# A change to a kernel

A Trainium2 kernel in raw Bass. Each change is traced through the code before it is run; then its result is given, and at the end why.

## The inputs

From the reference program:

~~~python
D_MODEL = 1024
BATCH = 1
SEQ = 256
DEPTH = 2
GRID_W = 64
CTX_LEN = 256
N_MOD = 9
D_FF = 2816
RMS_EPS = 1e-6
NEG_INF = -1e30
ROPE_THETA = 10000.0
N_MIX_GROUPS = 4
GROUP_W = D_MODEL // N_MIX_GROUPS
MIX_W = N_MIX_GROUPS * GROUP_W
MLA_HEADS = 4
MLA_NOPE = 64
MLA_ROPE = 32
MLA_V = GROUP_W // MLA_HEADS
MLA_Q_LORA = 256
MLA_KV_LORA = 128
MLA_QBLK = 128
NAT_HEADS = 4
NAT_HD = GROUP_W // NAT_HEADS
NAT_KR = 8
NAT_KC = 16
GDN_HEADS = 4
GDN_DK = 64
GDN_DV = GROUP_W // GDN_HEADS
GDN_CHUNK = 64
SSM_HEADS = 4
SSM_P = GROUP_W // SSM_HEADS
SSM_GROUPS = 2
SSM_STATE = 128
SSM_CHUNK = 128
CONV_K = 5
MLA_COLS = MLA_Q_LORA + MLA_KV_LORA + MLA_ROPE
NAT_COLS = 3 * GROUP_W
GDN_QK = GDN_HEADS * GDN_DK
GDN_QKV = 2 * GDN_QK + GDN_HEADS * GDN_DV
GDN_COLS = GDN_QKV + GROUP_W + 4 * GDN_HEADS
SSM_XBC = GROUP_W + 2 * SSM_GROUPS * SSM_STATE
SSM_COLS = GROUP_W + SSM_XBC + 2 * SSM_HEADS
IN_COLS = MLA_COLS + NAT_COLS + GDN_COLS + SSM_COLS
~~~

The reference program's inputs, by name, type and shape:

~~~text
x: float32 [1, 256, 1024]
c: float32 [1, 1024]
ctx: float32 [1, 256, 1024]
c_ctx: float32 [1024]
w_mod: float32 [2, 1024, 9216]
b_mod: float32 [2, 9216]
norm_g: float32 [2, 6, 1024]
ffn1_w1: float32 [2, 1024, 2816]
ffn1_w3: float32 [2, 1024, 2816]
ffn1_w2: float32 [2, 2816, 1024]
ffn2_w1: float32 [2, 1024, 2816]
ffn2_w3: float32 [2, 1024, 2816]
ffn2_w2: float32 [2, 2816, 1024]
w_in: float32 [2, 1024, 3256]
w_out: float32 [2, 1024, 1024]
mla_gq: float32 [2, 256]
mla_gkv: float32 [2, 128]
mla_wuq: float32 [2, 256, 384]
mla_wukv: float32 [2, 128, 512]
mla_gout: float32 [2, 256]
nat_rpb: float32 [2, 4, 15, 31]
nat_gout: float32 [2, 256]
gdn_conv_w: float32 [2, 5, 768]
gdn_a_log: float32 [2, 2, 4]
gdn_dt_bias: float32 [2, 2, 4]
gdn_gnorm: float32 [2, 64]
ssm_conv_w: float32 [2, 5, 768]
ssm_conv_b: float32 [2, 768]
ssm_a_log: float32 [2, 2, 4]
ssm_dt_bias: float32 [2, 2, 4]
ssm_d: float32 [2, 4]
ssm_gnorm: float32 [2, 256]
~~~

## The kernel

This version passes the check below. Parts that the changes do not touch are left out, as marked.

~~~python
from contextlib import ExitStack
import numpy as np
import concourse.bass as bass
from concourse import mybir
F32 = mybir.dt.float32
F32R = mybir.dt.float32r
ALU = mybir.AluOpType
ACT = mybir.ActivationFunctionType
AX = mybir.AxisListType.X
P = 128
RING = 4
SLOT = 8 * 272
# ... lines 13 to 15 left out
C_IDENT, C_ONES, C_TRI, C_NEG, C_HALF, C_NATM = 0, 128, 256, 512, 768, 896
C_COS, C_SIN, C_ROT, C_PAIR, C_LEV = 960, 1216, 1472, 1504, 1632
# ... lines 18 to 24 stand in the diff
    c[:, C_IDENT:C_IDENT + P] = j == i
    c[:, C_ONES:C_ONES + P] = 1.0
# ... lines 27 to 32 stand in the diff
    c[:, C_FLIP:C_FLIP + P] = (j // grid_w == i // grid_w) & (j % grid_w == grid_w - 1 - i % grid_w)
    q, k = grid_w - 1 - np.arange(P)[:, None] % grid_w, np.arange(grid_w)[None, :]
    first = np.clip(q - window // 2, 0, grid_w - window)
    c[:, C_NATM:C_NATM + grid_w] = np.where((k >= first) & (k < first + window), 0.0, NEG)
# ... lines 37 to 60 left out
def trunk(nc, out, consts, x, c, ctx, c_ctx, w_mod, b_mod, norm_g, ffn1_w1, ffn1_w3, ffn1_w2,
# ... lines 62 to 64 left out
    LAYERS, D, _ = w_in.shape
    KC = D // P
    FF = ffn1_w1.shape[2]
    FB = FF // P
    LAT, CTX = x.shape[1], ctx.shape[1]
    T = LAT + CTX
    HALF = CTX
    assert LAT == CTX == 256 and D == 1024 and FF == 2816
    NMOD = w_mod.shape[2] // D
# ... lines 74 to 76 left out
    MLA_SCALE, NAT_SCALE, GDN_SCALE = 96 ** -0.5, 64 ** -0.5, 64 ** -0.5
    PARTS = 2
    HB = FB // PARTS
    MOD_PIECES = NMOD * D // 256
    IN_PIECES = [[(1184, 256)], [(1440, 256)], [(1696, 256)], [(1952, 272)], [(2224, 256), (3248, 8)],
                 [(2480, 256)], [(2736, 256)], [(2992, 256)], [(0, 256)], [(256, 160)], [(416, 256)],
                 [(672, 256)], [(928, 256)]]
# ... lines 84 to 93 stand in the diff
                   (("out", l), OUT_PIECES, True)]
        stages += [((name, l, 1), count, True) for name, count in FFN_PIECES]
    PIECES, SPLIT, SPLIT_PIECE = {}, [], []
    def next_piece(name, is_split):
        PIECES.setdefault(name, []).append(len(SPLIT))
        SPLIT.append(len(SPLIT_PIECE) if is_split else None)
        if is_split:
            SPLIT_PIECE.append(len(SPLIT) - 1)
    for name, count, is_split in stages:
        for j in range(count):
# ... lines 104 to 109 stand in the diff
        MOD_PIECE += PIECES[place]
    FIRST_PIECES = [PIECES[name][0] for name in PIECES if name[0] in ("up0", "in")]
    def ffn_mod(l, f, part, j):
        place = MOD_AFTER.get((f"up{part}", l, f))
        if place is None or not 1 <= j <= MOD_PLAN[place]:
            return None
        return MOD_FIRST[place] + j - 1
    es = ExitStack()
    with es:
# ... lines 119 to 124 left out
        cst = sb("cst", [P, C_END])
# ... lines 126 to 129 left out
        modT = sb("modT", [P, LAYERS, NMOD * KC, 2])
        gpre = sb("gpre", [P, 3, KC, 2])
# ... lines 132 to 134 left out
        epsc = sb("epsc", [P, 2])
        std = sb("std", [P, 64])
        rst = sb("rst", [P, 64])
# ... lines 138 to 140 left out
        ps = [es.enter_context(nc.psum_tensor(f"bank{b}", [P, 512], F32)) for b in range(8)]
        sems = {}
        def sem(name):
            if name not in sems:
                sems[name] = es.enter_context(nc.semaphore(name))
            return sems[name]
        ident = cst[:, C_IDENT:C_IDENT + P]
        ones = cst[:, C_ONES:C_ONES + P]
# ... lines 149 to 153 left out
        def view(at, *shape, parts=slice(0, P)):
            n = int(np.prod(shape))
            v = arena[parts, at:at + n]
            if len(shape) == 1:
                return v
            names = "abcd"[:len(shape)]
            return v.rearrange(f"p ({' '.join(names)}) -> p {' '.join(names)}",
                               **{k: s for k, s in zip(names, shape)})
# ... lines 162 to 167 left out
        wh_in, wl_in = rounded("wh_in", 19584, 2, SLOT), rounded("wl_in", 23936, 2, SLOT)
        sq = view(16384, KC, T)
# ... lines 170 to 175 stand in the diff
        zgS = view(7232, NT, 264)
        cT = view(8288, 3, T)
# ... lines 178 to 231 left out
        weights_landed = [sem(f"weights_landed{s}") for s in range(RING)]
# ... lines 233 to 240 left out
        def linked(eng, s):
            count = [0]
            def link(ins):
                count[0] += 1
# ... lines 245 to 251 stand in the diff
        post_ready, y_gained = sem("post_ready"), sem("y_gained")
        inverse_ready, inverse_spread = sem("inverse_ready"), sem("inverse_spread")
        hh_ready, hl_ready = sem("hh_ready"), sem("hl_ready")
        row_copied, row_turned, mod_copied = sem("row_copied"), sem("row_turned"), sem("mod_copied")
# ... lines 256 to 260 left out
        x_ready, x_squared, x_scaled = sem("x_ready"), sem("x_squared"), sem("x_scaled")
        u_dve, u_act = sem("u_dve"), sem("u_act")
        sums_ready, rms_ready = sem("sums_ready"), sem("rms_ready")
# ... lines 264 to 286 left out
        def att_units(l):
            tiles = range(NT) if l < LAYERS - 1 else (2, 3)
# ... lines 289 to 295 left out
        def first_out(l):
            return 0 if l < LAYERS - 1 else CTX
# ... lines 298 to 301 left out
        def state_only(l, n):
            return n * P < first_out(l)
# ... lines 304 to 310 stand in the diff
            return (2 * PARTS + 1) * KC * l + (0, PARTS * KC, (PARTS + 1) * KC)[j]
        def halves(l, after):
            return (0, 1) if l < LAYERS - 1 or not after else (1,)
        def pre_halves(l, j):
            return halves(l, j == 2)
        def post_halves(l, j):
            return halves(l, j >= 1)
        def after(l, j):
            return (l, j + 1) if j < 2 else (l + 1, 0)
        def tiles_of(hs):
            return [2 * h + i for h in hs for i in range(2)]
        def wait_x(eng, q, m):
            if m in POOL_ADDS:
                eng.wait_ge(x_added, len(POOL_ADDS) * q + POOL_ADDS.index(m) + 1)
            else:
# ... lines 326 to 336 stand in the diff
            bounds = [MOD_FIRST["mix", l]]
            for count in counts:
                bounds.append(bounds[-1] + count)
            assert bounds[-1] == bounds[0] + MOD_PLAN["mix", l]
            pieces = list(zip(bounds, bounds[1:]))
# ... lines 342 to 345 left out
        def _(sp):
            def piece(n, srcs):
# ... lines 348 to 354 stand in the diff
                    sp.dma_start(dst, src).then_inc(weights_landed[n % RING], 16)
            def cols(n, k, w):
                return ring[:, n % RING, 0:k * w].rearrange("p (k w) -> p k w", k=k)
            def mod_piece(g):
                l, p = divmod(g, MOD_PIECES)
                n = MOD_PIECE[g]
                src = rows(w_mod[l])[:, :, p * 256:(p + 1) * 256]
                piece(n, [(cols(n, KC, 256)[:, h:h + 4, :], src[:, h:h + 4, :]) for h in (0, 4)])
            def mod_pieces(place, first=0, last=None):
                if place not in MOD_PLAN:
                    return
                for g in range(MOD_FIRST[place] + first, MOD_FIRST[place] + (last or MOD_PLAN[place])):
                    mod_piece(g)
# ... lines 368 to 379 left out
            def ffn(l, f, w1, w3, w2):
                for part in range(PARTS):
# ... lines 382 to 387 stand in the diff
                        piece(n, down(j, n))
            sp.dma_start(cst[:, 0:C_LEV], consts[:, 0:C_LEV]).then_inc(head_in, 16)
            sp.dma_start(cst[:, C_FLIP:C_END], consts[:, C_FLIP:C_END]).then_inc(head_in, 16)
            sp.dma_start(crow[0:8, :], c_ctx.rearrange("(k p) -> k p", p=P)).then_inc(head_in, 16)
            sp.dma_start(crow[8:16, :], c[0].rearrange("(k p) -> k p", p=P)).then_inc(head_in, 16)
            mod_pieces(("start", 0), last=RING)
            for t in range(NT):
                src = (ctx if t < 2 else x)[0, (t % 2) * P:(t % 2 + 1) * P, :]
                sp.dma_start(xin[:, t, :], src).then_inc(params_in, 16)
            dmas = NT
            for l in range(LAYERS):
# ... lines 399 to 416 left out
                for dst, src in rows_of:
                    sp.dma_start(dst, src).then_inc(params_in, 16)
                dmas += len(rows_of)
            sp.dma_start(cst[:, C_LEV:C_FLIP], consts[:, C_LEV:C_FLIP]).then_inc(params_in, 16)
# ... lines 421 to 423 left out
            for l in range(LAYERS):
                ffn(l, 0, ffn1_w1, ffn1_w3, ffn1_w2)
                wi, wo = rows(w_in[l]), rows(w_out[l])
                for j, ranges in enumerate(IN_PIECES):
                    n = PIECES["in", l][j]
# ... lines 429 to 432 left out
                                     (dst[:, :, w:w + w1], wi[:, :, c1:c1 + w1])])
# ... lines 434 to 441 stand in the diff
                with nc.allow_non_contiguous_dma(reason="Toeplitz expansion of the window bias"):
                    for t in range(2):
                        for rq in range(2):
                            for h in range(NH):
# ... lines 446 to 448 left out
                                sp.dma_start(dst, src).then_inc(nat_bias_in, 16)
                mod_pieces(("mix", l), first=RING)
# ... lines 451 to 455 left out
            sp.wait_ge(sem("out_copied"), 4)
            sp.dma_start(out.rearrange("b (t p) n -> p (b t) n", p=P), view(0, 2, D)).then_inc(sem("stored"), 16)
            sp.wait_ge(sem("stored"), 16)
        @block.tensor
        def _(pe):
            meet = meeting(pe)
            def landed(n):
                pe.wait_ge(weights_landed[n % RING], 32 * (n // RING + 1))
            def setup():
                pe.wait_ge(params_in, 16 * PARAM_DMAS)
                pe.wait_ge(mod_copied, START_EARLY)
# ... lines 467 to 478 left out
            def mod_turn(g, bank):
                pe.wait_ge(row_copied, g + 1)
                for b in range(2):
                    turned = pe.matmul(bank[:, 256 + 2 * b:258 + 2 * b], mod_row[:, b * P:(b + 1) * P],
                                       cst[:, C_SEL:C_SEL + 2], start=True, stop=True)
                turned.then_inc(row_turned, 1)
            def mod_product(g, bank, bank_free):
                n = MOD_PIECE[g]
                landed(n)
                if bank_free:
                    pe.wait_ge(mod_copied, bank_free)
                for k in range(KC):
# ... lines 491 to 497 stand in the diff
                for g in range(first, last):
                    mod_product(g, bank(g), g if g == first else max(g - len(banks) + 1, first))
                    if g > first and len(banks) == 2:
# ... lines 501 to 538 stand in the diff
                pe.matmul(bank, w_hi, x_lo, start=False, stop=False)
                return pe.matmul(bank, w_lo, x_hi, start=False, stop=last)
            def ffn(l, f, hs):
# ... lines 542 to 544 left out
                for part in range(PARTS):
                    g0 = FB * i + HB * part
                    for j, n in enumerate(PIECES[f"up{part}", l, f]):
                        b = SPLIT[n] % 2
                        pe.wait_ge(wl_ready, SPLIT[n] + 1)
# ... lines 550 to 553 left out
                        for g, k in order:
# ... lines 555 to 559 left out
                            if k == KC - 1:
                                last.then_inc((w1_done, pieces_done)[g], 1)
# ... lines 562 to 565 left out
                    for j, n in enumerate(PIECES[f"down{part}", l, f]):
                        b = SPLIT[n] % 2
                        pe.wait_ge(wl_ready, SPLIT[n] + 1)
# ... lines 569 to 575 left out
                        last.then_inc(pieces_done, 1)
            def proj(l):
                def product(n, k):
# ... lines 579 to 591 left out
                pe.wait_ge(wl_ready, SPLIT[PIECES["in", l][0]] + 1)
# ... lines 593 to 598 left out
                pe.drain().then_inc(pieces_done, 1)
                for n in range(2, NU):
                    j = UNITS[n][1]
                    if j != UNITS[n - 1][1]:
                        pe.wait_ge(wl_ready, SPLIT[PIECES["in", l][j]] + 1)
# ... lines 604 to 608 left out
                    if n == IN_LAST_UNIT[j]:
                        pe.drain().then_inc(pieces_done, 1)
                mod_work(*mix_pieces(l)["in"])
            def mla_prep(l):
# ... lines 613 to 616 left out
                pe.matmul(ps[7][:, :], ones, csq[:, 2, :], start=True, stop=True).then_inc(sem("c_sums"), 1)
                mods = mix_pieces(l)["mla"]
# ... lines 619 to 627 left out
                pe.wait_ge(mod_copied, mods[0][1])
# ... lines 629 to 646 left out
            def attention(l):
# ... lines 648 to 653 left out
                def scores(u):
# ... lines 655 to 666 left out
                    if biased:
                        last = pe.matmul(bank[:, CTX:T], flip, natb[:, t - 2, h, :], start=False, stop=True,
                                         skip_group_check=True)
                    last.then_inc(sem("att_scores"), 1)
                def turn(u):
                    _, t, _ = units[u]
# ... lines 673 to 731 left out
            def decays(bank, t, d, kind):
                last = pe.matmul(bank[:, :].rearrange("p (h n) -> p h n", h=NH), ident,
                                 negmask(d).unsqueeze(1).to_broadcast([P, NH, P]), start=True, stop=False,
                                 skip_group_check=True)
# ... lines 736 to 741 left out
            def invert(l):
                mods = mix_pieces(l)["invert"]
# ... lines 744 to 759 left out
                pe.wait_ge(mod_copied, mods[NT - 1][1])
# ... lines 761 to 788 left out
            def scan(l):
                for n in range(NT):
# ... lines 791 to 813 left out
                    mods = mix_pieces(l)["scan"][n]
# ... lines 815 to 841 left out
                    pe.wait_ge(mod_copied, mods[1])
# ... lines 843 to 863 left out
            def out_proj(l, hs):
                t0 = HALF * hs[0]
                for m in range(KC):
# ... lines 867 to 879 left out
                    if b == 1:
                        pe.drain().then_inc(pieces_done, 1)
# ... lines 882 to 891 left out
            pe.transpose(ps[1][:, 0:16], crow[0:16, :], ident[0:16, 0:16]).then_inc(cond_turned, 1)
# ... lines 893 to 898 left out
            pe.wait_ge(mod_copied, MOD_PLAN["start", 0])
# ... lines 900 to 920 left out
        def _(act):
# ... lines 922 to 924 left out
            def setup():
# ... lines 926 to 932 left out
                    A(xT[:, m, :], ps[(2 + m) % 8][:, :], ACT.Copy).then_inc(setup_copied, 1)
# ... lines 934 to 940 stand in the diff
            def mod_column_out(g, bank):
                l, p = divmod(g, MOD_PIECES)
                act.wait_ge(row_turned, g + 1)
                A(modT[:, l, 2 * p:2 * p + 2, :], bank[:, 256:260].rearrange("p (b v) -> p b v", b=2),
                  ACT.Copy).then_inc(mod_copied, 1)
            def mod_work(first, last, banks=(6,)):
                def bank(g):
                    return ps[banks[(g - first) % len(banks)]]
                for g in range(first, last):
                    if g > first and len(banks) == 2:
                        mod_column_out(g - 1, bank(g - 1))
                    mod_row_out(g, bank(g))
                    if g == last - 1 or len(banks) == 1:
                        mod_column_out(g, bank(g))
# ... lines 955 to 968 stand in the diff
                    act.wait_ge(post_ready, q + 1)
                act.wait_ge(y_sq, KC * q + m + 1)
                for h in hs:
                    y = uT[:, m, h * HALF:(h + 1) * HALF]
                    last = A(y, y, ACT.Copy, scale=gpost[:, j, m, h:h + 1])
                last.then_inc(y_gained, 1)
            def load_sqrt():
                A(small[:, 60:61], epsc[:, 0:1], ACT.Sqrt)
            def round_next(l, j):
                l2, j2 = after(l, j)
# ... lines 979 to 998 stand in the diff
                        act.wait_ge(x_scaled, 8 * p + m + 1)
                        A(u[:, m, 0:CTX], u[:, m, 0:CTX], ACT.Identity, scale=gpre[:, j, m, 0:1],
                          bias=modT[:, l, 3 * j * KC + m, 0:1]).then_inc(u_act, 1)
                    act.wait_ge(u_dve, 8 * p + m + 1)
                    if 0 in hs:
# ... lines 1004 to 1012 stand in the diff
                for part in range(PARTS):
                    up, down = PIECES[f"up{part}", l, f], PIECES[f"down{part}", l, f]
                    g0 = FB * i + HB * part
                    for j in range(HB):
                        if j < HB - 1:
                            round_piece(up[j + 1], 2048)
                        else:
                            round_piece(down[0], HB * P)
# ... lines 1021 to 1025 left out
                        if j and ffn_mod(l, f, part, j - 1) is not None:
                            mod_column_out(ffn_mod(l, f, part, j - 1), ps[6])
                        if ffn_mod(l, f, part, j) is not None:
                            mod_row_out(ffn_mod(l, f, part, j), ps[6])
                    if part == PARTS - 1:
                        load_sqrt()
                    for j in range(KC):
                        if j < KC - 1:
                            round_piece(down[j + 1], HB * P)
                        elif part + 1 < PARTS:
# ... lines 1036 to 1044 stand in the diff
                        to, b = unit[4]
                        if unit[1] == j and to == "cin":
                            act.wait_ge(conv_done, 12 * l + b + 1)
                            bias = prm[:, l, 180 + b - 6:181 + b - 6] if b >= 6 else 0.0
                            c = convT[:, b, first_of(l, unit[4]):T]
                            A(c, c, ACT.Silu, bias=bias)
# ... lines 1051 to 1054 left out
                for n, (kind, j, c0, w, (to, b)) in enumerate(UNITS):
# ... lines 1056 to 1059 left out
                    scale = 1.0
# ... lines 1061 to 1067 left out
                    elif to in ("cT", "nqkT"):
                        t0 = first_of(l, (to, b))
                        dst, src = {"cT": cT, "nqkT": nqkT}[to][:, b, t0:T], bank[:, t0:T]
                        scale = NAT_SCALE if to == "nqkT" and b < 2 else 1.0
# ... lines 1072 to 1075 left out
                    A(dst, src, ACT.Copy, scale=scale).then_inc(proj_copied, 1)
# ... lines 1077 to 1079 left out
            def mla_prep(l):
# ... lines 1081 to 1088 left out
                mods = mix_pieces(l)["mla"]
# ... lines 1090 to 1119 left out
            def scan_prep(l):
# ... lines 1121 to 1127 left out
                for b in range(4):
# ... lines 1129 to 1131 left out
                    A(qksq[:, b, a:T], ps[b][:, a:T], ACT.Sqrt, bias=epsc[:, 1:2] if b < 2 else epsc[:, 0:1],
                      scale=grow).then_inc(sem("qk_std"), 1)
                act.wait_ge(sem("gate_abs"), l + 1)
                A(gates[:, 2], gates[:, 1], ACT.Exp, scale=-1.0)
                A(gates[:, 7, :, 0:8], zgG[:, :, 256:264], ACT.Exp, scale=-1.0).then_inc(sem("gate_exp"), 1)
# ... lines 1137 to 1148 left out
            def exps(bank, dst, t, d, kind, s):
                for h in range(NH):
                    c0 = d * 8 + kind * 4 + h
                    last = A(dst[:, d, h * P:(h + 1) * P], bank[:, h * P:(h + 1) * P], ACT.Exp,
                             bias=gates[:, 1, t, c0:c0 + 1])
                last.then_inc(s, 1)
            def invert(l):
# ... lines 1156 to 1170 left out
                def spread(dst, src, t):
                    for q in range(4):
                        o = slice(32 * q, 32 * q + 32)
                        at = src[o, :, :].rearrange("p x (d t h) -> p d t h x", d=2, t=NT)
                        last = A(dst.rearrange("p d (h n) -> p d h n", h=NH)[o, :, :, o], at[:, :, t], ACT.Copy)
                    return last
                def place(t):
                    spread(UT[:, :, t, :], lane_c, t)
                    act.wait_ge(sem("tm_zero"), NT * l + t + 1)
                    spread(Tms[t % 2], lane_a, t).then_inc(sem("tu_set"), 1)
# ... lines 1181 to 1192 left out
            def scan(l):
                for n in range(NT):
# ... lines 1195 to 1200 left out
                    mods = mix_pieces(l)["scan"][n]
# ... lines 1202 to 1208 left out
                for b in range(4):
                    act.wait_ge(sem("scan_feature_major"), 4 * l + b + 1)
                    at = (195, 195, 193, 194)[b]
                    A(uT[:, 4 + b, t0:T], ps[b][:, t0:T], ACT.Copy, scale=prm[:, l, at:at + 1])
            def out_proj(l, hs):
                t0 = HALF * hs[0]
                for j in range(OUT_PIECES):
                    round_piece(PIECES["out", l][j], 2048)
                    if j == 0:
                        for m in range(KC):
                            A(uh[:, m, t0:T], uT[:, m, t0:T], ACT.Copy).then_inc(uh_ready, 1)
                    for m in range(2 * j - 4, 2 * j - 2):
# ... lines 1221 to 1227 stand in the diff
                    act.wait_ge(sem("out_turned"), i + 1)
                    A(view(i * 512, 512), ps[i][:, :], ACT.Copy).then_inc(sem("out_copied"), 1)
# ... lines 1230 to 1259 left out
        def _(dve):
            meet = meeting(dve)
            link = linked(dve, sem("dve_link"))
            V = nc.vector
            TT, STT, TS = V.tensor_tensor, V.scalar_tensor_tensor, V.tensor_scalar
# ... lines 1265 to 1268 left out
            def setup():
                V.memset(epsc[:, 0:1], EPS)
                V.memset(epsc[:, 1:2], EPS * GDN_SCALE ** -2).then_inc(sem("const_set"), 1)
                for n in range(GATE_CREDIT):
                    V.memset(small[:, 52 + n:53 + n], 0.0).then_inc(gated, 1)
                    V.memset(small[:, 54 + n:55 + n], 0.0).then_inc(hl_ready, 1)
                for n in range(Y_CREDIT):
# ... lines 1276 to 1282 stand in the diff
                b = SPLIT[n] % 2
                TT(low[:, b, 0:floats], at, high[:, b, 0:floats].bitcast(F32), ALU.subtract
                   ).then_inc(wl_ready, 1)
            def neg_a():
                for l in range(LAYERS):
                    link(TS(gpar[:, l, 16:32], gpar[:, l, 16:32], -1.0, None, ALU.mult))
            def part(l, i):
                return modT[:, l, i * KC:(i + 1) * KC, :]
            def pre_gains(l, j):
                dve.wait_ge(mod_copied, MOD_PIECES * l + 12 * j + 8)
                both = modT[:, l, 3 * j * KC:(3 * j + 2) * KC, :]
                link(TT(both, both, wide(prm[:, l, 3 * j * KC:(3 * j + 2) * KC], 2), ALU.add))
                g = wide(prm[:, l, 72 + 2 * j * KC:72 + (2 * j + 1) * KC], 2)
                link(STT(gpre[:, j], part(l, 3 * j + 1), 1.0, g, ALU.add, ALU.mult))
                V.memset(small[:, 58:59], 0.0).then_inc(mod_ready, 1)
            def post_gains(l, j):
                dve.wait_ge(mod_copied, MOD_PIECES * l + 12 * j + 12)
                gate = part(l, 3 * j + 2)
                link(TT(gate, gate, wide(prm[:, l, (3 * j + 2) * KC:(3 * j + 3) * KC], 2), ALU.add))
                g = wide(prm[:, l, 72 + (2 * j + 1) * KC:72 + (2 * j + 2) * KC], 2)
# ... lines 1303 to 1310 stand in the diff
                hs = pre_halves(l, j)
                t0 = HALF * hs[0]
                p, n = 3 * l + j, 6 * l + 2 * j
                u, high, low = (u_in, uTh, ul_in) if j == 1 else (uT, uh, ul)
# ... lines 1315 to 1332 stand in the diff
            def y_block(q, j, m, y1, y, t0):
                dve.wait_ge(y_copied, y1 + Y_CREDIT)
                if m >= 2:
                    dve.wait_ge(y_summed, (KC - 2) * q + m - 1)
                dst = yacc if m == 0 else ysq_of(j)
                TT(dst[:, t0:T], y, y, ALU.mult).then_inc(y_sq, 1)
                if 1 <= m < KC - 1:
                    dve.wait_ge(y_sq, KC * q + m + 1)
                    TT(yacc[:, t0:T], yacc[:, t0:T], ysq_of(j)[:, t0:T], ALU.add).then_inc(y_summed, 1)
            def postnorm(l, j, hs):
                t0 = HALF * hs[0]
                q, n = 3 * l + j, 6 * l + 2 * j + 1
                norm(n, hs)
                dve.wait_ge(inverse_spread, n + 1)
                for m in range(KC + 1):
                    if m < KC:
                        y = uT[:, m, t0:T]
                        dve.wait_ge(y_gained, KC * q + m + 1)
                        TT(y, y, ps[POST_BANK][:, t0:T], ALU.mult).then_inc(y_scaled, 1)
                    if m and m - 1 not in POOL_ADDS:
                        dve.wait_ge(y_scaled, KC * q + m)
                        x = xT[:, m - 1, t0:T]
                        TT(x, x, uT[:, m - 1, t0:T], ALU.add).then_inc(x_ready, 1)
            def ffn(l, f, hs):
# ... lines 1357 to 1359 left out
                for part in range(PARTS):
                    up, down = PIECES[f"up{part}", l, f], PIECES[f"down{part}", l, f]
                    g0 = FB * i + HB * part
                    for j in range(HB):
                        if j < HB - 1:
# ... lines 1365 to 1371 stand in the diff
                        dve.wait_ge(hh_ready, g0 + j + 1)
                        TT(hl[:, j, t0:T], ht, hh[:, j, t0:T].bitcast(F32), ALU.subtract).then_inc(hl_ready, 1)
                    if part == PARTS - 1:
                        post_gains(l, 2 * f)
                    for j in range(KC):
                        if j < KC - 1:
# ... lines 1378 to 1384 stand in the diff
                            V.tensor_copy(y, bank).then_inc(y_copied, 1)
                        else:
                            TT(y, y, bank, ALU.add).then_inc(y_copied, 1)
                        if part == PARTS - 1:
                            y_block(q, 2 * f, j, y0 + KC * part + j + 1, y, t0)
                postnorm(l, 2 * f, hs)
# ... lines 1391 to 1408 left out
            def mla_prep(l):
# ... lines 1410 to 1442 left out
                TT(nb, nb, mask, ALU.add).then_inc(sem("bias_masked"), 1)
            def attention(l):
# ... lines 1445 to 1447 left out
                def top(u):
                    _, t, _ = units[u]
# ... lines 1450 to 1453 left out
                def copy(u):
                    _, t, _ = units[u]
# ... lines 1456 to 1461 left out
                def scale(u):
# ... lines 1463 to 1482 left out
                sums = small[:, 24:32].rearrange("p (m t) -> p m t", m=2)[:, :, a:a + n]
                V.tensor_reduce(sums, att_sq[:, :, a:a + n, :], AX, ALU.add).then_inc(sem("att_sums"), 1)
# ... lines 1485 to 1490 left out
            def scan_prep(l):
# ... lines 1492 to 1494 left out
                for w, raw in enumerate((zgG[:, :, 264:272], zgS[:, :, 256:264])):
                    for d in range(2):
                        bias = gpar[:, l, d * 8 + w * 4:d * 8 + w * 4 + 4].unsqueeze(1).to_broadcast([P, NT, 4])
# ... lines 1498 to 1560 left out
            def lanes(l):
# ... lines 1562 to 1567 left out
                for j in range(31):
                    n, w = 31 - j, j + 1
                    product = lane_p[:, 0:n * w].rearrange("p (x c) -> p x c", x=n)
# ... lines 1571 to 1676 left out
            def add_out(n, ts, out_tm, from_state, within, tmp, egc, done):
                for d in range(2):
                    o = slice(d * 256, d * 256 + 256)
                    first = n % 2 == 0
# ... lines 1681 to 1690 left out
                last.then_inc(done, 1)
# ... lines 1692 to 1730 left out
        def _(pool):
# ... lines 1732 to 1737 left out
            def split_first(n, floats, parts=(wh, wl)):
                pool.wait_ge(wh_ready, SPLIT[n] + 1)
                pool.wait_ge(wl_ready, SPLIT[n])
# ... lines 1741 to 1744 left out
            def postnorm(l, j, hs):
                t0 = HALF * hs[0]
                for m in POOL_ADDS:
                    pool.wait_ge(y_scaled, KC * (3 * l + j) + m + 1)
                    x = xT[:, m, t0:T]
                    G.tensor_tensor(x, x, uT[:, m, t0:T], ALU.add).then_inc(x_added, 1)
# ... lines 1751 to 1755 left out
            def prenorm(l, j):
                low_rest(l, j, HALF * pre_halves(l, j)[0], *((u_in, uTh, ul_in) if j == 1 else (uT, uh, ul)))
            G.memset(scT[:, :], 0.0).then_inc(sem("sc_zero"), 1)
            meet()
            for l in range(LAYERS):
# ... lines 1761 to 1767 left out
                pool.wait_ge(u_dve, 8 * (3 * l + 2))
# ... lines 1769 to 1840 left out
~~~

## The check

Each version is built for the chip and then run in the instruction-level simulator with its race detector on. The run must end, and the outputs must be finite and agree with the reference within bounds. A version can fail by a data race, a semaphore race, a deadlock, NaN or inf, wrong values, a read of memory that it has not written, or a refusal by the build. The simulator fills memory that was never written with NaN and refuses most reads of bytes that still belong to an earlier tile.

## Change 1, to the kernel above

~~~diff
--- before.py
+++ after.py
@@ -18,7 +18,8 @@
 C_FLIP = C_LEV + 2 * len(LEVELS) * P
 C_DIR = C_FLIP + P
 C_SEL = C_DIR + 2
-C_END = C_SEL + 2
+C_TILE = C_SEL + 2
+C_END = C_TILE + 4
 def constants(grid_w, window, theta, rope, lat):
     c = np.zeros((P, C_END), np.float32)
     j, i = np.arange(P)[:, None], np.arange(P)[None, :]
@@ -27,6 +28,8 @@
     for d, keep in enumerate((j <= i, j >= i)):
         c[:, C_TRI + d * P:C_TRI + (d + 1) * P] = keep
         c[:, C_NEG + d * P:C_NEG + (d + 1) * P] = np.where(keep, 0.0, NEG)
+    for tile in range(4):
+        c[32 * tile, C_TILE + tile] = 1.0
     for v in range(2):
         c[:, C_SEL + v] = np.arange(P) % 32 == v
     c[:, C_PAIR:C_PAIR + P] = (j // 64) == (i // 64)
@@ -84,10 +87,13 @@
     IN_WIDTH = [sum(w for _, w in ranges) for ranges in IN_PIECES]
     OUT_PIECES = D // 256
     FFN_PIECES = [(f"{way}{part}", count) for part in range(PARTS) for way, count in (("up", HB), ("down", KC))]
-    MOD_PLAN = {("start", 0): 8, ("ffn0", 0): 9, ("ffn1", 0): 3, ("mix", 0): 36, ("mix", 1): 16}
+    MOD_PLAN = {("start", 0): 8, ("ffn0", 0): 9, ("ffn1", 0): 3, ("gap0", 0): 5, ("mix", 0): 21, ("gap1", 0): 5,
+                ("gap2", 0): 5, ("gap0", 1): 5, ("mix", 1): 11}
     assert sum(MOD_PLAN.values()) == LAYERS * MOD_PIECES
     stages = [(("start", 0), MOD_PLAN["start", 0], False)]
     MOD_AFTER = {("up0", 0, 0): ("ffn0", 0), ("up1", 0, 0): ("ffn1", 0)}
+    GAP_BEFORE = {("in", 0): ("gap0", 0), ("up0", 0, 1): ("gap1", 0), ("up0", 1, 0): ("gap2", 0),
+                  ("in", 1): ("gap0", 1)}
     for l in range(LAYERS):
         stages += [((name, l, 0), count, True) for name, count in FFN_PIECES]
         stages += [(("in", l), len(IN_PIECES), True), (("mix", l), MOD_PLAN["mix", l], False),
@@ -104,6 +110,9 @@
             next_piece(name, is_split)
             if name in MOD_AFTER and 1 <= j <= MOD_PLAN[MOD_AFTER[name]]:
                 next_piece(MOD_AFTER[name], False)
+            if name in GAP_BEFORE and j == 0:
+                for _ in range(MOD_PLAN[GAP_BEFORE[name]]):
+                    next_piece(GAP_BEFORE[name], False)
     MOD_FIRST, MOD_PIECE = {}, []
     for place, count in MOD_PLAN.items():
         MOD_FIRST[place] = len(MOD_PIECE)
@@ -170,6 +179,7 @@
         silu_t = view(27648, 2, T)
         sq_in, u_in = view(8192, KC, T), view(0, KC, T)
         ul_spare = view(7680, T)
+        root, inverse = view(28160, P), view(28288, P)
         yacc = view(28672, T)
         convT = view(0, 12, T)
         zgG = view(6144, NT, 272)
@@ -245,7 +255,7 @@
                 ins.then_inc(s, 1)
                 eng.wait_ge(s, count[0])
             return link
-        pieces_done = sem("pieces_done")
+        pieces_done, mods_done = sem("pieces_done"), sem("mods_done")
         wh_ready, wl_ready = sem("wh_ready"), sem("wl_ready")
         uh_ready, ul_ready = sem("uh_ready"), sem("ul_ready")
         ul_pool, x_added = sem("ul_pool"), sem("x_added")
@@ -304,7 +314,7 @@
         def outputs_before(l, n):
             return NT * l + n - sum(state_only(l, i) for i in range(n))
         POOL_ADDS = (2, 5)
-        POST_BANK, PRE_BANK, NORM_AT = 5, 4, 56
+        POST_BANK, PRE_BANK = 5, 4
         def split_before(l, j):
             return KC * (4 * l + {0: 0, 1: 1, "out": 2, 2: 3}[j])
         def y_before(l, j):
@@ -326,11 +336,17 @@
                 eng.wait_ge(x_ready, (KC - len(POOL_ADDS)) * q + m + 1 - sum(a < m for a in POOL_ADDS))
         def wait_low(eng, l, j, k):
             eng.wait_ge(ul_pool if k % 2 else ul_ready, split_before(l, j) // 2 + k // 2 + 1)
+        def gap_mods(l, j):
+            place = (f"gap{j}", l)
+            first = MOD_FIRST.get(place, 0)
+            return list(range(first, first + MOD_PLAN.get(place, 0)))
+        def quadrants(hs):
+            return slice(64 * hs[0], P)
         def ysq_of(j):
             return silu_t[:, 0, :] if j == 1 else ul_spare
         def squares_of(j):
             return sq_in if j == 1 else sq
-        MIX_PIECES = ((2, 3, 3, 4, 1, 1, 1, 2, 2, 5), (1, 2, 2, 2, 1, 1, 1, 0, 0, 6))
+        MIX_PIECES = ((0, 2, 2, 2, 1, 1, 1, 1, 1, 4), (0, 1, 2, 2, 1, 1, 0, 0, 0, 4))
         def mix_pieces(l):
             counts = list(MIX_PIECES[l])
             counts[7:9] = [counts[7]] * NT + [counts[8]] * NT
@@ -348,7 +364,7 @@
                 if n >= RING:
                     before = SPLIT[n - RING]
                     if before is None:
-                        sp.wait_ge(pieces_done, n - RING + 1)
+                        sp.wait_ge(mods_done, MOD_PIECE.index(n - RING) + 1)
                     else:
                         sp.wait_ge(wl_ready, before + 1)
                 for dst, src in srcs:
@@ -382,6 +398,8 @@
                     up, down = up_srcs(rows(w1[l]), rows(w3[l]), part), down_srcs(rows(w2[l]), part)
                     for j, n in enumerate(PIECES[f"up{part}", l, f]):
                         piece(n, up(j, n))
+                        if j == 0:
+                            mod_pieces(GAP_BEFORE.get((f"up{part}", l, f)))
                         if ffn_mod(l, f, part, j) is not None:
                             mod_piece(ffn_mod(l, f, part, j))
                     for j, n in enumerate(PIECES[f"down{part}", l, f]):
@@ -434,8 +452,10 @@
                     else:
                         (c0, w), = ranges
                         piece(n, [(dst[:, h:h + 4, :], wi[:, h:h + 4, c0:c0 + w]) for h in (0, 4)])
+                    if j == 0:
+                        mod_pieces(GAP_BEFORE[("in", l)])
                 mod_pieces(("mix", l), last=RING)
-                sp.wait_ge(pieces_done, PIECES["in", l][-1] + 1)
+                sp.wait_ge(pieces_done, SPLIT[PIECES["in", l][-1]] + 1)
                 sp.dma_start(mlaw[:, 0:768].rearrange("p (k n) -> p k n", k=2), rows(mla_wuq[l])
                              ).then_inc(mla_w_in, 16)
                 sp.dma_start(mlaw[:, 768:1280], mla_wukv[l]).then_inc(mla_w_in, 16)
@@ -491,7 +511,7 @@
                     at = slice(32 * (k % 4), 32 * (k % 4) + 32)
                     product = pe.matmul(bank[at, 256:512], scT[:, 2 * k:2 * k + 32], ring[:, n % RING, k * 256:(k + 1) * 256],
                                         start=k < 4, stop=k >= 4)
-                product.then_inc(pieces_done, 1)
+                product.then_inc(mods_done, 1)
             def mod_work(first, last, banks=(6,)):
                 def bank(g):
                     return ps[banks[(g - first) % len(banks)]]
@@ -501,38 +521,57 @@
                         mod_turn(g - 1, bank(g - 1))
                     if g == last - 1 or len(banks) == 1:
                         mod_turn(g, bank(g))
-            def spread(n, bank, tiles):
+            def spread(n, bank, hs):
                 pe.wait_ge(inverse_ready, n + 1)
-                for i in tiles:
+                at = quadrants(hs)
+                for i in tiles_of(hs):
                     last = pe.matmul(bank[:, i * P:(i + 1) * P],
-                                     rst[:, NORM_AT + i:NORM_AT + i + 1].to_broadcast([P, P]), ident,
-                                     start=True, stop=True)
+                                     cst[at, C_TILE + i:C_TILE + i + 1].to_broadcast([P - at.start, P]),
+                                     inverse[at, :], start=True, stop=True)
                 last.then_inc(inverse_spread, 1)
-            def token_sums(bank, squares, tiles, first, last):
-                for i in tiles:
-                    done = pe.matmul(bank[:, 2 * i:2 * i + 2], squares[:, i * P:(i + 1) * P], ones[:, 0:2],
-                                     start=first and i == tiles[0], stop=last, skip_group_check=True)
+            def token_sums(bank, squares, hs, first, last):
+                for i in tiles_of(hs):
+                    done = pe.matmul(bank[32 * i:32 * i + 32, 0:P], ones[:, 0:32], squares[:, i * P:(i + 1) * P],
+                                     start=first, stop=last)
                 return done
-            def prenorm(l, j):
-                tiles = tiles_of(pre_halves(l, j))
-                n = 6 * l + 2 * j
+            def prenorm(l, j, mods=()):
+                hs = pre_halves(l, j)
+                turn = None
+                left = list(mods)
                 for m in range(KC):
                     pe.wait_ge(x_squared, 8 * (3 * l + j) + m + 1)
-                    done = token_sums(ps[PRE_BANK], squares_of(j)[:, m, :], tiles, m == 0, m == KC - 1)
+                    done = token_sums(ps[PRE_BANK], squares_of(j)[:, m, :], hs, m == 0, m == KC - 1)
+                    if left and m % 2 == 0:
+                        g = left.pop(0)
+                        if turn is not None:
+                            mod_turn(turn, mod_bank(turn))
+                        mod_product(g, mod_bank(g), g - 1)
+                        turn = g
                 done.then_inc(sums_ready, 1)
-                spread(n, ps[PRE_BANK], tiles)
-            def postnorm(l, j):
-                tiles = tiles_of(post_halves(l, j))
-                n, q = 6 * l + 2 * j + 1, 3 * l + j
+                if turn is not None:
+                    mod_turn(turn, mod_bank(turn))
+                spread(6 * l + 2 * j, ps[PRE_BANK], hs)
+                if turn is not None:
+                    pe.wait_ge(mod_copied, turn + 1)
+            def mod_bank(g):
+                return ps[0 if g % 2 else 6]
+            def postnorm(l, j, mods):
+                hs = post_halves(l, j)
+                q = 3 * l + j
+                for g in mods:
+                    mod_product(g, mod_bank(g), g)
                 pe.wait_ge(y_summed, (KC - 2) * (q + 1))
-                token_sums(ps[POST_BANK], yacc, tiles, True, False)
+                token_sums(ps[POST_BANK], yacc, hs, True, False)
                 pe.wait_ge(y_sq, KC * (q + 1))
-                token_sums(ps[POST_BANK], ysq_of(j), tiles, False, True).then_inc(sums_ready, 1)
-                spread(n, ps[POST_BANK], tiles)
+                token_sums(ps[POST_BANK], ysq_of(j), hs, False, True).then_inc(sums_ready, 1)
+                for g in mods:
+                    mod_turn(g, mod_bank(g))
+                spread(6 * l + 2 * j + 1, ps[POST_BANK], hs)
             def gap(l, j):
-                postnorm(l, j)
+                mods = gap_mods(l, j)
+                postnorm(l, j, mods[:1])
                 if after(l, j)[0] < LAYERS:
-                    prenorm(*after(l, j))
+                    prenorm(*after(l, j), mods[1:])
             def split_product(bank, w_parts, x_parts, first, last):
                 (w_hi, w_lo), (x_hi, x_lo) = w_parts, x_parts
                 pe.matmul(bank, w_hi, x_hi, start=first, stop=False)
@@ -934,7 +973,7 @@
                 for l in range(LAYERS):
                     link(A(gpar[:, l, 16:32], gpar[:, l, 16:32], ACT.Exp))
             def mod_row_out(g, bank):
-                act.wait_ge(pieces_done, MOD_PIECE[g] + 1)
+                act.wait_ge(mods_done, g + 1)
                 if g:
                     act.wait_ge(row_turned, g)
                 A(mod_row[:, :], bank[:, 256:512], ACT.Copy).then_inc(row_copied, 1)
@@ -955,14 +994,12 @@
             def round_piece(n, floats, high=wh):
                 act.wait_ge(weights_landed[n % RING], 32 * (n // RING + 1))
                 if SPLIT[n] >= 2:
-                    act.wait_ge(pieces_done, SPLIT_PIECE[SPLIT[n] - 2] + 1)
+                    act.wait_ge(pieces_done, SPLIT[n] - 1)
                 A(high[:, SPLIT[n] % 2, 0:floats], ring[:, n % RING, 0:floats], ACT.Copy).then_inc(wh_ready, 1)
             def norm(n, bank, hs):
                 act.wait_ge(sums_ready, n + 1)
-                a = 2 * hs[0]
-                sums = bank[:, 2 * a:8].rearrange("p (t n) -> p t n", n=2)[:, :, 0]
-                A(std[:, NORM_AT + a:NORM_AT + 4], sums, ACT.Sqrt, bias=epsc[:, 0:1], scale=1.0 / D
-                  ).then_inc(rms_ready, 1)
+                at = quadrants(hs)
+                A(root[at, :], bank[at, 0:P], ACT.Sqrt, bias=epsc[at, 0:1], scale=1.0 / D).then_inc(rms_ready, 1)
             def gain(l, j, m, hs):
                 q = 3 * l + j
                 if m == 0:
@@ -979,20 +1016,32 @@
                 if l2 == LAYERS:
                     return
                 if j2 == 1:
-                    act.wait_ge(pieces_done, PIECES["down1", l, 0][-1] + 1)
+                    act.wait_ge(pieces_done, SPLIT[PIECES["down1", l, 0][-1]] + 1)
                     round_piece(PIECES["in", l2][0], KC * IN_WIDTH[0], wh_in)
                 else:
                     round_piece(PIECES["up0", l2, j2 // 2][0], 2048)
-            def prenorm(l, j):
+            def mod_bank(g):
+                return ps[0 if g % 2 else 6]
+            def prenorm(l, j, mods=()):
                 hs = pre_halves(l, j)
                 t0 = HALF * hs[0]
                 p = 3 * l + j
                 u, high = (u_in, uTh) if j == 1 else (uT, uh)
+                left = list(mods)
+                column = None
                 for m in range(KC):
                     if p:
                         wait_x(act, p - 1, m)
                     A(squares_of(j)[:, m, t0:T], xT[:, m, t0:T], ACT.Square).then_inc(x_squared, 1)
+                    if left and m % 2 == 1:
+                        g = left.pop(0)
+                        if column is not None:
+                            mod_column_out(column, mod_bank(column))
+                        mod_row_out(g, mod_bank(g))
+                        column = g
                 norm(6 * l + 2 * j, ps[PRE_BANK], hs)
+                if column is not None:
+                    mod_column_out(column, mod_bank(column))
                 act.wait_ge(mod_ready, p + 1)
                 for m in range(KC):
                     if 0 in hs:
@@ -1004,9 +1053,17 @@
                         act.wait_ge(u_act, 8 * p + m + 1)
                     A(high[:, m, t0:T], u[:, m, t0:T], ACT.Copy).then_inc(uh_ready, 1)
             def gap(l, j):
-                norm(6 * l + 2 * j + 1, ps[POST_BANK], post_halves(l, j))
+                mods = gap_mods(l, j)
+                hs = post_halves(l, j)
+                for g in mods[:1]:
+                    mod_row_out(g, mod_bank(g))
+                norm(6 * l + 2 * j + 1, ps[POST_BANK], hs)
+                for m in range(KC - 2, KC):
+                    gain(l, j, m, hs)
+                for g in mods[:1]:
+                    mod_column_out(g, mod_bank(g))
                 if after(l, j)[0] < LAYERS:
-                    prenorm(*after(l, j))
+                    prenorm(*after(l, j), mods[1:])
             def ffn(l, f, hs):
                 t0 = HALF * hs[0]
                 i = 2 * l + f
@@ -1036,9 +1093,8 @@
                             round_piece(PIECES[f"up{part + 1}", l, f][0], 2048)
                         else:
                             round_next(l, 2 * f)
-                        if part == PARTS - 1 and j:
+                        if part == PARTS - 1 and 1 <= j < KC - 1:
                             gain(l, 2 * f, j - 1, hs)
-                gain(l, 2 * f, KC - 1, hs)
             def proj(l):
                 def convolved(j):
                     for n, unit in enumerate(UNITS):
@@ -1221,7 +1277,7 @@
                         if m >= 0:
                             gain(l, 1, m, hs)
                 round_next(l, 1)
-                for m in range(2 * OUT_PIECES - 4, KC):
+                for m in range(2 * OUT_PIECES - 4, KC - 2):
                     gain(l, 1, m, hs)
             def store():
                 for i in range(4):
@@ -1276,7 +1332,7 @@
                     V.memset(small[:, 56 + n:57 + n], 0.0).then_inc(y_copied, 1)
             def split_rest(n, floats, parts=(wh, wl)):
                 dve.wait_ge(wh_ready, SPLIT[n] + 1)
-                if n - 1 in FIRST_PIECES:
+                if SPLIT[n] and SPLIT_PIECE[SPLIT[n] - 1] in FIRST_PIECES:
                     dve.wait_ge(wl_ready, SPLIT[n])
                 at = ring[:, n % RING, 0:floats]
                 high, low = parts
@@ -1303,8 +1359,8 @@
                 STT(gpost[:, j], gate, 1.0 if j == 1 else 0.5, g, ALU.mult, ALU.mult).then_inc(post_ready, 1)
             def norm(n, hs):
                 dve.wait_ge(rms_ready, n + 1)
-                at = slice(NORM_AT + 2 * hs[0], NORM_AT + 4)
-                V.reciprocal(rst[:, at], std[:, at]).then_inc(inverse_ready, 1)
+                at = quadrants(hs)
+                V.reciprocal(inverse[at, :], root[at, :]).then_inc(inverse_ready, 1)
             def split_in(l, j):
                 split_rest(PIECES["in", l][j], KC * IN_WIDTH[j], (wh_in, wl_in))
             def prenorm(l, j):
@@ -1315,18 +1371,16 @@
                 pre_gains(l, j)
                 norm(n, hs)
                 dve.wait_ge(inverse_spread, n + 1)
-                for m in range(KC + 2):
+                for m in range(KC + 1):
                     if m < KC:
                         if p:
                             wait_x(dve, p - 1, m)
                         TT(u[:, m, t0:T], xT[:, m, t0:T], ps[PRE_BANK][:, t0:T], ALU.mult).then_inc(x_scaled, 1)
-                    if 1 <= m <= KC:
-                        dve.wait_ge(x_scaled, 8 * p + m)
+                        dve.wait_ge(x_scaled, 8 * p + m + 1)
+                        TS(u[:, m, CTX:T], u[:, m, CTX:T], gpre[:, j, m, 1:2],
+                           modT[:, l, 3 * j * KC + m, 1:2], ALU.mult, ALU.add).then_inc(u_dve, 1)
+                    if m % 2 == 1:
                         b = m - 1
-                        TS(u[:, b, CTX:T], u[:, b, CTX:T], gpre[:, j, b, 1:2],
-                           modT[:, l, 3 * j * KC + b, 1:2], ALU.mult, ALU.add).then_inc(u_dve, 1)
-                    if m >= 2 and m % 2 == 0:
-                        b = m - 2
                         dve.wait_ge(uh_ready, split_before(l, j) + b + 1)
                         TT(low[:, b, t0:T], u[:, b, t0:T], high[:, b, t0:T].bitcast(F32), ALU.subtract
                            ).then_inc(ul_ready, 1)
@@ -1365,7 +1419,7 @@
                             split_rest(up[j + 1], 2048)
                         else:
                             split_rest(down[0], HB * P)
-                        dve.wait_ge(pieces_done, up[j] + 1)
+                        dve.wait_ge(pieces_done, SPLIT[up[j]] + 1)
                         dve.wait_ge(silu_done, g0 + j + 1)
                         ht = silu_t[:, j % 2, t0:T]
                         TT(ht, ht, ps[2 * (j % 2) + 1][:, t0:T], ALU.mult).then_inc(gated, 1)
@@ -1378,7 +1432,7 @@
                             split_rest(down[j + 1], HB * P)
                         elif part + 1 < PARTS:
                             split_rest(PIECES[f"up{part + 1}", l, f][0], 2048)
-                        dve.wait_ge(pieces_done, down[j] + 1)
+                        dve.wait_ge(pieces_done, SPLIT[down[j]] + 1)
                         y = uT[:, j, t0:T]
                         bank = ps[Y_BANKS[j % 2]][:, t0:T]
                         if part == 0:
~~~

### Trace

1. Hunks in order.
- Constants: `C_TILE` adds 4 columns to `cst`, with 1.0 at row `32*tile`.
- `MOD_PLAN`, `GAP_BEFORE`, `next_piece`: gap pieces follow piece 0 of four stages.
- Arena: `root` at 28160 and `inverse` at 28288, 128 floats each.
- Semaphore `mods_done`; `NORM_AT` goes.
- `gap_mods`, `quadrants` and a new `MIX_PIECES`.
- SP: waits on `mods_done`, gap pieces, `SPLIT` in the mla wait.
- PE: `mod_product`, `spread`, `token_sums`, `prenorm`, `postnorm`, `gap`; banks 0 and 6.
- ACT: `mod_row_out`, `round_piece`, `norm`, mods in `prenorm`, two late gains.
- DVE: `split_rest`, `norm`, the `prenorm` loop, `pieces_done` counts.

2. Plan sums. 8+9+3+5+21+5+5+5+11 = 72 = 2*36. `MIX_PIECES` with entries 7 and 8 repeated NT=4 times: 9+4+4+4 = 21, and 7+0+0+4 = 11. Both meet the `bounds` assert. `MOD_FIRST`: start 0, ffn0 8, ffn1 17, gap0/0 20, mix0 25, gap1 46, gap2 51, gap0/1 56, mix1 61. This dict order is also the piece order, so `MOD_PIECE` rises.

3. Are gains still available when DVE asks? `pre_gains` needs 36l+12j+8: (0,0) 8 of 8; (0,1) 20, all made by ffn1; (0,2) 32 of 46; (1,0) 44 of 46; (1,1) 56, reached at the end of gap2; (1,2) 68 of 72. `post_gains` needs 36l+12j+12: 12, 24, 36, 48, 60, 72, each reached in time (gap0/0 ends at 25, gap1 at 51, gap0/1 at 61). No wait asks for a later piece.

4. `pieces_done` now counts split pieces only. `round_piece` needs split piece SPLIT-2 done, a count of SPLIT-1: agrees. DVE uses `SPLIT[up[j]] + 1` and `SPLIT[down[j]] + 1`. SP frees a mod slot by `MOD_PIECE.index(n - RING) + 1`, and ACT waits `g + 1`, both matching one increment per `mod_product`. Any other `pieces_done` wait would stand in omitted lines.

5. `split_rest`: a gap piece now separates in[0] from in[1], so `n - 1` would no longer name the Pool's piece. `SPLIT_PIECE[SPLIT[n] - 1] in FIRST_PIECES` still does, so DVE's `wl_ready` increment stays ordered after Pool's.

6. Ring supply around gap0/0, with in[0]=N: gap pieces N+1..N+5, in[1]=N+6. N+4 waits for in[0]'s `wl_ready`, N+5 for g0's `mods_done`, N+6 for g1's. ACT rounds in[0] in `round_next` before the gap. Pool's `split_first` call site is left out; its body waits only on `wh_ready` and the previous `wl_ready`, both met by then. If Pool split after its prenorm, g3 would starve, but no printed line shows that. SP's issue order (piece 0, gap, ffn mod) equals the numbering.

7. Does the PE/ACT interleave close a cycle? Take g0=20.
- PE: product 20, post sums, turn 20 (needs the row copy), spread. ACT: row 20 first, then norm, gains 6 and 7, then column 20. Turn 20 precedes PE's spread wait, so this closes.
- PE prenorm m=0: product 21, `mod_copied >= 20`. ACT m=1: row 21, needing `row_turned >= 21`, given by turn 20.
- PE m=2: turn 21, product 22 needing `mod_copied >= 21`, given by ACT's column 20 before prenorm. ACT m=3: column 21, row 22.
- m=4: turn 22, product 23 needing 22. m=6: turn 23, product 24 needing 23, given by column 22 at ACT m=5. ACT m=7: column 23, row 24.
- PE signals `sums_ready` before turn 24; ACT runs norm and then column 24. PE finally waits for 25. Every wait has an earlier producer.

8. Banks for mods alternate 6 and 0. Product g waits for `mod_copied >= g-1`, so g-2, the last mod user of that bank, is out. gap2 starts with g=51 in bank 0 straight after down1: bank 0's last up reader is DVE's j=10 multiply, whose `hl` that down phase consumes. `Y_BANKS` and the out_proj banks are left out; banks 4 and 5 carry the norm sums, which the mods avoid. In prenorm, product 21 follows `x_squared`, hence the finished y reads. The final `mod_copied` wait protects proj and ffn from leftover reads.

9. `token_sums` writes `bank[32*i:32*i+32, 0:P]` with 32 columns of ones: M=32, N=128, one quadrant per tile. The Trainium skill's PSUM page says `first_mm` clears one bank times the written quadrants, so four interleaved groups at 32i do not clear each other. `mod_product` interleaves quadrants in the same form, and 128 fp32 columns fit the bank. Dropping `skip_group_check` leaves separate regions, each started and stopped once.

10. `spread`: out[m,t] = sum over k of `cst[k, C_TILE+i]*inverse[k,t]` = inverse[32i, t], the token scale wanted. For hs=(1,), `at` is 64..127: tiles 2 and 3 have ones at rows 64 and 96, K=64, and every row of `root` and `inverse` there was written. `cst` columns up to `C_END` arrive in the same DMA as `C_SEL`. ACT's read of the sums precedes `inverse_ready`, so the spread's overwrite of columns 0:128 is ordered.

11. Overlaps in the arena. `silu_t` covers 27648..28672, so `root` and `inverse` lie in `silu_t[:, 1]`; `yacc` starts at 28672. The last `silu_t[:, 1]` use is j=9; its readers produce `hh` and `hl`, consumed before the post sums. The next silu write follows PE's spread. `wl_in` ends at 23936+4352 = 28288, so `root` is floats 2048..2175 of its buffer 1. Does a split land there during the gap? in[0] and in[1] are 8*256 = 2048 floats, ending at 28160 exactly. The 272-wide in[3] needs in[1] done by PE, after prenorm. It closes. Mixer views in the omitted lines cannot be tested at this address.

12. Reuse: the next `root` write needs new `sums_ready`, after PE's spread, after DVE's reciprocal. DVE's next `inverse` write follows the earlier `inverse_spread`. Ordered both ways.

13. Gains: ffn does m=0..5 (`1 <= j < KC - 1`), out_proj 0..3 and then 4, 5, gap 6 and 7. `y_gained` gets eight increments in order, and DVE's postnorm waits for them only after the norm.

14. DVE prenorm: `x_scaled` is waited for as 8p+m+1 before the TS on the same m. Low parts at m=1,3,5,7 give b=0,2,4,6, the former set; trip m=8 is empty. `uh_ready` for b needs `u_dve` b+1, already issued. For m<KC, ACT's `u[:, m, 0:CTX]` and DVE's `CTX:T` are disjoint.

15. `modT`: gap0 columns 40..49 are not read by prenorm(0,1) (24..39); gap2 writes 30..39 of layer 1 while prenorm(1,0) reads 0..15. Disjoint.

16. No fault follows from the printed lines. The riskiest access is `root` inside `silu_t` and `wl_in`, closed by the 2048-float width of in[0] and in[1] and the `pieces_done` wait before in[3]. What remains uncertain is Pool's split position and the hidden bank choice. The forecast is a pass.

Verdict before the run: it passes the check (chance of passing: 77 in 100).

### Result

The version passed the check.

## Why change 1 passed

A near version deadlocked:

~~~text
DeadlockException: Deadlock detected!
simulate(): machine quiescent with 49 timeline(s) still parked — deadlock:
  core 0 I-13445: parked on SemWait { wait: SyncWait { sync_type: semaphore, id: 105, ant_name: Some("pieces_done"), wait_mode: sem_ge_imm, wait_value: Some(60), wait_reg: None }, receive_overhead_ns: 4 }
  core 0 I-16117: parked on SemWait { wait: SyncWait { sync_type: semaphore, id: 136, ant_name: Some("rms_ready"), wait_mode: sem_ge_imm, wait_value: Some(2), wait_reg: None }, receive_overhead_ns: 7 }
[cut]
~~~

From that version to this one (the hunks that bear on the fault; 6 others are left out):

~~~diff
--- before.py
+++ after.py
@@ -256,5 +256,5 @@
                 eng.wait_ge(s, count[0])
             return link
-        pieces_done = sem("pieces_done")
+        pieces_done, mods_done = sem("pieces_done"), sem("mods_done")
         wh_ready, wl_ready = sem("wh_ready"), sem("wl_ready")
         uh_ready, ul_ready = sem("uh_ready"), sem("ul_ready")
@@ -365,5 +365,5 @@
                     before = SPLIT[n - RING]
                     if before is None:
-                        sp.wait_ge(pieces_done, n - RING + 1)
+                        sp.wait_ge(mods_done, MOD_PIECE.index(n - RING) + 1)
                     else:
                         sp.wait_ge(wl_ready, before + 1)
@@ -512,5 +512,5 @@
                     product = pe.matmul(bank[at, 256:512], scT[:, 2 * k:2 * k + 32], ring[:, n % RING, k * 256:(k + 1) * 256],
                                         start=k < 4, stop=k >= 4)
-                product.then_inc(pieces_done, 1)
+                product.then_inc(mods_done, 1)
             def mod_work(first, last, banks=(6,)):
                 def bank(g):
@@ -974,5 +974,5 @@
                     link(A(gpar[:, l, 16:32], gpar[:, l, 16:32], ACT.Exp))
             def mod_row_out(g, bank):
-                act.wait_ge(pieces_done, MOD_PIECE[g] + 1)
+                act.wait_ge(mods_done, g + 1)
                 if g:
                     act.wait_ge(row_turned, g)
~~~

PE does not work through the pieces in number order. The code numbers `in[0]` of layer 0 as 58 (8 start + 11 + 9 + 8 + 11 + 3 + 8) and gap pieces 59 to 63 after it, but `gap` runs `mod_product` on piece 59 before `proj` uses piece 58.

In the near version, one `pieces_done` counted both kinds. At the gap PE had finished 58 pieces, and the product of piece 59 raised the count to 59. ACT's `mod_row_out` waited for `MOD_PIECE[g] + 1` = 60. The printed wait of I-13445 has this value. SP's wait before it loads piece 63 (`n - RING + 1`) also asks for 60, so the line fits either engine. PE then needs `row_copied` for `mod_turn`, so it cannot reach `proj`; ACT cannot reach `norm`. The parked wait for `rms_ready` 2 fits DVE's `norm(1, ...)`. Engine names are inferred from the code.

SP's `n - RING + 1` had the same flaw for slots that gap pieces free.

Here `product.then_inc(mods_done, 1)` and `act.wait_ge(mods_done, g + 1)` count modulation pieces only, which PE finishes in order of g; `pieces_done` counts split pieces, finished in split order. The rule is from the code: a count names a piece only if the increments come in numbering order. The simulator pass says nothing of a chip; no chip run is shown.

The trace in hindsight. The forecast was right. Step 4 (`g + 1`, one increment per product) with step 7's interleave decided it, but the trace never said that gap products overtake `in[0]`.

Step 3 is false in "(1,0) 44 of 46": gap1 is done too, so 51 are available.

Step 4 is false in "Any other `pieces_done` wait would stand in omitted lines": the diff prints two more, ACT's in `round_next` and SP's before the `mlaw` loads. Both now count by `SPLIT`, so they agree.

Step 8 is false in "bank 0's last up reader is DVE's j=10 multiply": `ps[2 * (j % 2) + 1]` at j=10 is bank 1; bank 0's reader is not printed.

Step 6 (Pool's split site), step 8 (`Y_BANKS`, out_proj banks) and step 11 (mixer views) rested on left-out lines. The pass settles these doubts for the simulator.

To carry over. When pieces are consumed out of their numbering order, check that every wait threshold on a shared completion counter still names the intended piece, or that each in-order stream has its own counter.
